# A change to a kernel

A Trainium2 kernel in raw Bass. Each change is traced through the code before it is run; then its result is given, and at the end why.

## The inputs

From the reference program:

~~~python
D_MODEL = 1024
BATCH = 1
SEQ = 1024
DEPTH = 1
N_META = 16
NORM_EPS = 1e-6
RWKV_HEADS = 16
RWKV_HEAD_DIM = 64
RWKV_WIDTH = RWKV_HEADS * RWKV_HEAD_DIM
DECAY_LORA = 64
AAA_LORA = 64
GATE_LORA = 128
RWKV_GN_EPS = 64e-5
RWKV_COLS = 3 * RWKV_WIDTH + DECAY_LORA + AAA_LORA + GATE_LORA
DIFF_HEADS = 8
DIFF_HEAD_DIM = 64
DIFF_V_DIM = 2 * DIFF_HEAD_DIM
DIFF_QK_WIDTH = DIFF_HEADS * 2 * DIFF_HEAD_DIM
DIFF_V_WIDTH = DIFF_HEADS * DIFF_V_DIM
DIFF_COLS = 2 * DIFF_QK_WIDTH + DIFF_V_WIDTH
ROPE_THETA = 500000.0
ROPE_DIM = DIFF_HEAD_DIM // 4
Q_BLOCK = 128
GATE_COLS = 2 * D_MODEL
IN_COLS = RWKV_COLS + DIFF_COLS + GATE_COLS
N_GROUPS = 4
EXPERTS_PER_GROUP = 8
N_EXPERTS = N_GROUPS * EXPERTS_PER_GROUP
TOP_K = 2
EXPERT_FF = 512
MOE_BLOCK = 128
kernel_name = 'hybrid_rwkv7_diffattn_hmoe'
~~~

The reference program's inputs, by name, type and shape:

~~~text
x: float32 [1, 1024, 1024]
meta_tokens: float32 [16, 1024]
norm1_w: float32 [1, 1024]
w_in: float32 [1, 1024, 8448]
rwkv_mu: float32 [1, 3328]
rwkv_w0: float32 [1, 1024]
rwkv_w2: float32 [1, 64, 1024]
rwkv_a0: float32 [1, 1024]
rwkv_a2: float32 [1, 64, 1024]
rwkv_g2: float32 [1, 128, 1024]
rwkv_k_k: float32 [1, 1024]
rwkv_k_a: float32 [1, 1024]
rwkv_r_k: float32 [1, 16, 64]
rwkv_ln_w: float32 [1, 1024]
rwkv_ln_b: float32 [1, 1024]
q_norm_w: float32 [1, 64]
k_norm_w: float32 [1, 64]
lambda_q1: float32 [1, 64]
lambda_k1: float32 [1, 64]
lambda_q2: float32 [1, 64]
lambda_k2: float32 [1, 64]
diff_subln_w: float32 [1, 128]
w_branch_rwkv: float32 [1, 1024, 1024]
w_branch_diff: float32 [1, 1024, 1024]
w_out: float32 [1, 1024, 1024]
norm2_w: float32 [1, 1024]
router_group_w: float32 [1, 1024, 4]
router_group_b: float32 [1, 4]
router_expert_w: float32 [1, 1024, 32]
router_expert_b: float32 [1, 32]
expert_w_gate: float32 [1, 32, 1024, 512]
expert_w_up: float32 [1, 32, 1024, 512]
expert_w_down: float32 [1, 32, 512, 1024]
~~~

## The kernel

This version passes the check below. Parts that the changes do not touch are left out, as marked.

~~~python
import math
from contextlib import ExitStack
import numpy as np
import concourse.bass as bass
from concourse import mybir
F32 = mybir.dt.float32
F32R = mybir.dt.float32r
I32 = mybir.dt.int32
BF16 = mybir.dt.bfloat16
U32 = mybir.dt.uint32
ALU = mybir.AluOpType
ACT = mybir.ActivationFunctionType
AX = mybir.AxisListType
META, SEQ, D = 16, 1024, 1024
T = META + SEQ
TT = 104
NT = T // TT
KD = D // 128
EPS = 1e-6
RH, RD = 16, 64
LW, LA, LG = 64, 64, 128
RWKV_COLS = 3 * D + LW + LA + LG
RT = RWKV_COLS // 128
GT = 2 * D // 128
DH, DD = 8, 64
DIFF_COL = RWKV_COLS
GATE_COL = RWKV_COLS + 3 * D
ROPE, THETA = DD // 4, 500000.0
OPEN = 16
CP = 348
TP = 3 * CP
# ... lines 32 to 34 left out
    def __init__(self, eng, sem, start=0):
        self.eng, self.sem, self.n = eng, sem, start
# ... lines 37 to 46 left out
    def sem(name, first=OPEN):
        sems.append((nc.alloc_semaphore(name), first))
        return sems[-1][0]
# ... lines 50 to 57 left out
def constants(nc, c):
    with ExitStack() as st:
        sb, ps, sem, begin = scope(nc, st)
# ... lines 61 to 63 left out
        def _(pool):
# ... lines 65 to 67 left out
            nc.gpsimd.affine_select(out=c.ident[:], in_=c.ident[:], compare_op=ALU.not_equal, fill=1.0,
                                    base=0, pattern=[[-1, 128]], channel_multiplier=1).then_inc(zeroed, 1)
            pool.wait_ge(zeroed, 3 + OPEN)
def norm1(nc, c):
    with ExitStack() as st:
        sb, ps, sem, begin = scope(nc, st)
# ... lines 74 to 88 left out
        def _(pool):
            for x in (c.uH, c.uL):
                nc.gpsimd.memset(x[:, :, T:TP].bitcast(F32), 0.0).then_inc(padded, 1)
# ... lines 92 to 95 left out
        def _(sp):
            sp.dma_start(h[0:META, 0, :], c.meta_tokens).then_inc(h_in[0], 16)
            sp.dma_start(h[META:TT, 0, :], c.x[0, 0:TT - META, :]).then_inc(h_in[0], 16)
            sp.dma_start(w[:], c.norm1_w.to_broadcast([TT, D])).then_inc(w_in, 16)
            for t in range(1, NT):
                sp.dma_start(h[:, t, :], c.x[0, t * TT - META:(t + 1) * TT - META, :]).then_inc(h_in[t], 16)
# ... lines 102 to 107 left out
        def _(act):
# ... lines 109 to 115 left out
            for t in range(NT):
# ... lines 117 to 119 left out
                nc.scalar.copy(wide(c.uH, t), turned(t)).then_inc(high, 1)
# ... lines 121 to 147 left out
NF = RH // 2
NP = 10
MU_R, MU_K, MU_V, W0, A0, K_K, K_A, R_K, LN_W, LN_B = range(NP)
KAP, RHAT, BHAT, KHAT, VAL, BONUS, GATED = range(7)
DECAY = math.exp(-0.5)
def project_recurrent(nc, c):
# ... lines 154 to 159 stand in the diff
        wL = sb("pf_wL", [128, 2, KD, 128], F32R)
        xs = sb("pf_xs", [128, 2, TP + 1])
        xo = sb("pf_xo", [128, 2, TP])
        lo = sb("pf_lo", [128, 2, T])
        mk = sb("pf_mk", [128, T])
        mr = sb("pf_mr", [128, T])
        v = sb("pf_v", [128, T])
        sw = sb("pf_sw", [128, T])
        a = sb("pf_a", [128, 2, T])
        run = sb("pf_run", [128, T])
        P = sb("pf_P", [128, T])
        Pp = sb("pf_Pp", [128, T])
        Pi = sb("pf_Pi", [128, T])
        kn = sb("pf_kn", [128, T])
        kk = sb("pf_kk", [128, T])
        b_ = sb("pf_b", [128, T])
        kp = sb("pf_kp", [128, T])
        bon = sb("pf_bon", [128, T])
        g = sb("pf_g", [128, T])
# ... lines 179 to 181 left out
        par = sb("pf_par", [128, NP, NF])
        rest = sb("pf_rest", [128, 4, NF])
# ... lines 184 to 189 left out
        acc = ps("pf_acc", [128, 2, 3, 512])
        wide = ps("pf_wide", [128, 2, 512])
        w_ready = [sem(f"pf_w_ready{s}") for s in range(2)]
        high = [sem(f"pf_high{s}") for s in range(2)]
# ... lines 194 to 200 stand in the diff
        wa_in, g2_in = [sem(f"pf_wa_in{z}") for z in range(2)], [sem(f"pf_g2_in{z}") for z in range(2)]
        KINDS = ("wa", "g", "ss", "bs")
# ... lines 203 to 206 left out
        w_v = c.w_in.rearrange("o (p k) f -> p (o k) f", k=KD)
        block = begin()
# ... lines 209 to 215 stand in the diff
        AC = ["ta", "kk2", "P", "Pp", "Pi"]
        PO = ["kh", "b", "bh"]
        dv = lambda p, name: len(DV) * p + DV.index(name) + 1 + OPEN
        ac = lambda p, name: len(AC) * p + AC.index(name) + 1 + OPEN
        po = lambda p, name: len(PO) * p + PO.index(name) + 1 + OPEN
# ... lines 221 to 228 left out
        def _(pool):
            tt = nc.gpsimd.tensor_tensor
            nc.gpsimd.memset(zero[:], 0.0).then_inc(zeroed, 1)
            for p in range(NF):
# ... lines 233 to 243 left out
        def _(sp):
            row = lambda ap: ap.rearrange("o (f p) -> (o f) p", p=128)
            mu = c.rwkv_mu
            def load(n):
                s = n % 2
                if n >= 2:
                    sp.wait_ge(low[s], n // 2 + OPEN)
                sp.dma_start(w[:, s], w_v[:, :, COLS[n] * 128:COLS[n] * 128 + 128]).then_inc(w_ready[s], 16)
# ... lines 252 to 260 left out
            def store(p, j):
                src, what, done = {KAP: (Pp, prep_dve, dv(p, "kap")), RHAT: (P, prep_dve, dv(p, "rh")),
                                   BHAT: (b_, prep_pool, po(p, "bh")), KHAT: (kh, prep_pool, po(p, "kh")),
                                   VAL: (v, mixed, 3 * p + 5 + OPEN), BONUS: (bon, wide_read["bs"], 3 * p + 3 + OPEN),
                                   GATED: (g, wide_read["g"], 3 * p + 3 + OPEN)}[j]
                sp.wait_ge(what, done)
                sp.dma_start(c.rwD[p, j], src[:]).then_inc(stored[j], 16)
            for j, src in enumerate((mu[:, 0:D], mu[:, D:2 * D], mu[:, 2 * D:3 * D], c.rwkv_w0, c.rwkv_a0,
                                     c.rwkv_k_k, c.rwkv_k_a, c.rwkv_r_k.rearrange("o h d -> o (h d)"),
                                     c.rwkv_ln_w, c.rwkv_ln_b)):
                sp.dma_start(rows_[NF * j:NF * j + NF, :], row(src)).then_inc(consts, 16)
            sp.dma_start(rows_[NF * NP:NF * NP + 2, :], row(mu[:, 3 * D:RWKV_COLS])).then_inc(consts, 16)
            load_lora(0)
            load_lora(1)
            for n in range(2, NTILE + 1):
                if n == 8:
# ... lines 277 to 285 stand in the diff
                    if p >= 0 and j == 0:
                        for x in js:
                            store(p, x)
                p, j = pair_of(n - 6)
                if p >= 0 and j == 0 and p + 2 < NF:
# ... lines 291 to 296 stand in the diff
                sp.wait_ge(stored[j], 16 * NF + OPEN)
        @block.tensor
        def _(pe):
            def wide_piece(kind, p, j):
                lo_, hi = PIECES[j]
                if kind == "ss":
                    if j == 0:
                        pe.wait_ge(prep_act, ac(p, "kk2"))
                    if j == 2:
                        pe.wait_ge(wide_read["ss"], 3 * p + 1 + OPEN)
                    elif p == 0:
                        pe.wait_ge(wide_read["wa"], 6 + OPEN)
                    else:
                        pe.wait_ge(wide_read["bs"], 3 * (p - 1) + 2 + j + OPEN)
                    last = mm(wide[:, (j + 1) % 2, 0:hi - lo_], ones[:], kn[:, lo_:hi], start=True, stop=True)
                elif kind == "g":
                    if j == 0:
                        pe.wait_ge(g2_in[p % 2], 16 * (p // 2) + 16 + OPEN)
                        pe.wait_ge(lora, 2 + OPEN)
                    pe.wait_ge(wide_read["g"], 3 * p + 1 + OPEN) if j == 2 else pe.wait_ge(wide_read["ss"], 3 * p + 2 + j + OPEN)
                    last = mm(wide[:, j % 2, 0:hi - lo_], g2[:, p % 2, :], lo[:, 1, lo_:hi], start=True, stop=True)
                elif kind == "wa":
                    if j == 0:
                        pe.wait_ge(wa_in[p % 2], 32 * (p // 2) + 32 + OPEN)
                        if p == 0:
                            pe.wait_ge(par_read, 2 + OPEN)
                            pe.wait_ge(lora, 1 + OPEN)
                        else:
                            pe.wait_ge(wide_read["g"], 3 * p + OPEN)
                    else:
                        pe.wait_ge(wide_read["wa"], 6 * p + 2 * j + OPEN)
                    for h in range(2):
                        last = mm(wide[:, h, 0:hi - lo_], wa[half(h), p % 2, :], lo[half(h), 0, lo_:hi], start=True, stop=True)
                else:
                    if j == 0:
                        pe.wait_ge(prep_dve, dv(p, "rk"))
                        pe.wait_ge(wide_read["wa"], 6 * p + 12 + OPEN) if p + 1 < NF else pe.wait_ge(wide_read["g"], 3 * p + 3 + OPEN)
                    if j == 2:
                        pe.wait_ge(wide_read["bs"], 3 * p + 1 + OPEN)
                    last = mm(wide[:, j % 2, 0:hi - lo_], ones[:], rk[:, lo_:hi], start=True, stop=True)
                last.then_inc(wide_done[kind], 1)
            FILL = ({2: ("wa", 0, 0), 4: ("wa", 0, 1), 6: ("wa", 0, 2)},
                    {0: ("bs", -1, 0), 1: ("bs", -1, 1), 3: ("bs", -1, 2), 5: ("ss", 0, 0), 6: ("ss", 0, 1)},
                    {1: ("ss", 0, 2), 3: ("g", 0, 0), 4: ("g", 0, 1), 6: ("g", 0, 2)})
            def multiply(n):
                s = n % 2
                p, slot = pair_of(n)
                pe.wait_ge(low[s], n // 2 + 1 + OPEN)
                if n >= 2:
                    pe.wait_ge(evicted, n - 1 + OPEN)
                for k in range(KD):
                    for j, (ww, uu) in enumerate(((wH, c.uH), (wH, c.uL), (wL, c.uH))):
# ... lines 349 to 366 stand in the diff
            if n >= 2:
                act.wait_ge(product[s], n // 2 + OPEN)
            nc.scalar.copy(wH[:, s], w[:, s]).then_inc(high[s], 1)
        @block.scalar
        def _(act):
            def evict(n):
                s = n % 2
# ... lines 374 to 381 stand in the diff
                for j, (lo_, hi) in enumerate(PIECES):
                    act.wait_ge(wide_done["wa"], 3 * p + j + 1 + OPEN)
# ... lines 384 to 407 left out
            def squares(p):
                act.wait_ge(mixed, 3 * p + 3 + OPEN)
                nc.scalar.activation(kn[:], mk[:], ACT.Square, scale=q(K_K, p)).then_inc(prep_act, 1)
            def gate(p):
                for j, (lo_, hi) in enumerate(PIECES):
# ... lines 413 to 415 left out
                    nc.scalar.copy(g[:, lo_:hi], wide[:, j % 2, 0:hi - lo_]).then_inc(wide_read["g"], 1)
# ... lines 417 to 423 left out
            act.wait_ge(par_read, 6 + OPEN)
            act.wait_ge(made, 6 + OPEN)
# ... lines 426 to 432 stand in the diff
                    nc.scalar.activation(lo[0:64, 0, :], lo[0:64, 0, :], ACT.Tanh).then_inc(lora, 1)
                elif n == 1:
                    act.wait_ge(mixed, 2 + OPEN)
                    nc.scalar.activation(lo[:, 1, :], lo[:, 1, :], ACT.Sigmoid).then_inc(lora, 1)
                    decay_and_rate(0)
                elif j == 0:
# ... lines 439 to 441 left out
                elif j == 1:
                    roots(p, (2,))
# ... lines 444 to 449 stand in the diff
            def split_low(n):
                s = n % 2
                dve.wait_ge(high[s], n // 2 + 1 + OPEN)
                tt(wL[:, s], w[:, s], wH[:, s], ALU.subtract).then_inc(low[s], 1)
            def mix(n):
                p, j = pair_of(n)
                dve.wait_ge(evicted, n + 1 + OPEN)
                dst = lo[:, j, :] if p < 0 else (mk, mr, v)[j][:]
                if p > 0 and j == 1:
                    dve.wait_ge(wide_done["bs"], 3 * p + OPEN)
                if p > 0 and j == 2:
                    dve.wait_ge(stored[VAL], 16 * p + OPEN)
                tt(dst, xs[:, n % 2, 0:T], xo[:, n % 2, 0:T], ALU.add).then_inc(mixed, 1)
# ... lines 463 to 472 left out
            def scaled_key(p):
                dve.wait_ge(prep_act, ac(p, "ta"))
                dve.wait_ge(mixed, 3 * p + 3 + OPEN)
                tt(kp[:], kp[:], mk[:], ALU.mult).then_inc(prep_dve, 1)
            def reading(p):
                dve.wait_ge(mixed, 3 * p + 4 + OPEN)
# ... lines 479 to 485 left out
            def recips(p, parts):
# ... lines 487 to 490 left out
                for t in parts:
                    part = slice(t * T // RC, (t + 1) * T // RC)
# ... lines 493 to 501 left out
            def bonus(p, pieces):
                for j in pieces:
                    lo_, hi = PIECES[j]
                    dve.wait_ge(wide_done["bs"], 3 * p + j + 1 + OPEN)
                    if j == 0:
                        dve.wait_ge(mixed, 3 * p + 5 + OPEN)
                        if p > 0:
                            dve.wait_ge(stored[BONUS], 16 * p + OPEN)
                    tt(bon[:, lo_:hi], wide[:, j % 2, 0:hi - lo_], v[:, lo_:hi], ALU.mult).then_inc(wide_read["bs"], 1)
# ... lines 511 to 513 left out
            for h in range(2):
                nc.vector.memset(ones[half(h), half(h)], 1.0).then_inc(made, 1)
                nc.vector.memset(xs[:, h, 0:1], 0.0).then_inc(made, 1)
            split_low(0)
            split_low(1)
            dve.wait_ge(par_turned, 1 + OPEN)
            nc.vector.tensor_copy(par[:], wide[:, 0, 0:NP * NF].rearrange("p (n f) -> p n f", n=NP)).then_inc(par_read, 1)
            nc.vector.tensor_copy(lmu[:, 0], wide[:, 0, NP * NF:NR]).then_inc(par_read, 1)
# ... lines 522 to 526 left out
            ts(rest[:, 3], par[:, K_A], -1.0, 1.0, ALU.mult, ALU.add).then_inc(par_read, 1)
            for n in range(NTILE):
                p, j = pair_of(n)
# ... lines 530 to 536 stand in the diff
                        chunk_sums(0)
                elif j == 0:
                    scaled_key(p)
                    if p > 0:
                        bonus(p - 1, (2,))
                elif j == 1:
                    reading(p)
                    recips(p, (0, 1) if p + 1 < NF else range(RC))
                    if p + 1 == NF:
                        removal(p)
                elif p + 1 < NF:
# ... lines 548 to 552 left out
def project_heads(nc, c):
    NB = 2 * D // 512
    G = 512 // DD
    with ExitStack() as st:
        sb, ps, sem, begin = scope(nc, st)
# ... lines 558 to 570 left out
        stg = sb("ph_stg", [128, 2, 4, T])
        vst = sb("ph_vst", [TT, 2, 512])
        acc = ps("ph_acc", [TT, 2, 512])
# ... lines 574 to 599 left out
        def _(sp):
            for j, src in enumerate((c.q_norm_w, c.k_norm_w)):
                sp.dma_start(nw[:, j, :], src.to_broadcast([TT, DD])).then_inc(tables, 16)
            sp.dma_start(cos[:], c.rope_cos).then_inc(tables, 16)
            sp.dma_start(sin[:], c.rope_sin).then_inc(tables, 16)
            for j in range(2):
                sp.dma_start(c.gw[:, j], w_v[:, :, GATE_COL + 128 * j:GATE_COL + 128 * j + 128]).then_inc(early_in, 16)
# ... lines 607 to 610 left out
        def multiply(pe, b, t, slot, blk=None):
            for k in range(KD):
                if blk is not None:
                    pe.wait_ge(low, KD * blk + k + 1 + OPEN)
                for j, (uu, ww) in enumerate(((c.uH, wH), (c.uH, wL), (c.uL, wH))):
                    last = nc.tensor.matmul(acc[:, slot, :], uu[:, k, t * TT:(t + 1) * TT], ww[:, b, k, :],
                                            start=(k == 0 and j == 0), stop=(k == KD - 1 and j == 2))
            last.then_inc(product, 1)
        def split_high(act, b, blk, k):
            if k == 0:
                act.wait_ge(w_ready, 16 * blk + OPEN)
            nc.scalar.copy(wH[:, b, k], w[:, k]).then_inc(high, 1)
        def split_low(dve, b, blk, k):
            dve.wait_ge(high, KD * blk + k + 1 + OPEN)
            nc.vector.tensor_tensor(wL[:, b, k], w[:, k], wH[:, b, k], ALU.subtract).then_inc(low, 1)
        @block.tensor
        def _(pe):
# ... lines 628 to 635 left out
            for x in range(QK + U):
# ... lines 637 to 639 left out
                elif x >= QK + 2:
# ... lines 641 to 645 left out
        def _(act):
            def stage(x):
# ... lines 648 to 652 left out
                nc.scalar.copy(stg[:, b, :, t * TT:(t + 1) * TT],
# ... lines 654 to 659 left out
            for x in range(QK):
# ... lines 661 to 663 left out
                nc.scalar.activation(sq[:, s, :], acc[:, s, :], ACT.Square).then_inc(sq_done, 1)
# ... lines 665 to 672 left out
            for u in range(U):
# ... lines 674 to 677 left out
                nc.scalar.copy(vst[:, u % 2, :], acc[:, u % 2, :]).then_inc(v_copied, 1)
# ... lines 679 to 681 left out
                act.dma_start(c.vD[t, :, b * 512:(b + 1) * 512], vst[:, u % 2, :]).then_inc(v_stored[u % 2], 16)
            for s in range(2):
                act.wait_ge(stored[s], 16 * NI + OPEN)
# ... lines 685 to 695 stand in the diff
                    for u in range(U):
                        s = u % 2
# ... lines 698 to 707 left out
                        ch(nc.vector.tensor_tensor(q3, acc[:, s, :].rearrange("p (g d) -> p g d", g=G),
# ... lines 709 to 712 left out
                        if 1 <= t <= KD:
                            split_low(dve, 1 - b, 2 * i + b + 1, t - 1)
            for k in range(KD):
                split_low(dve, 1, NB + 1, k)
# ... lines 717 to 733 left out
def attention(nc, c):
    with ExitStack() as st:
        sb, ps, sem, begin = scope(nc, st)
        NB = NS + 1
        q = sb("at_q", [128, 2, T])
        k = sb("at_k", [128, 2, T])
# ... lines 740 to 752 left out
        e = sb("at_e", [TS, 2, 2, T])
        a = sb("at_a", [TS, 2, T])
# ... lines 755 to 771 left out
        mixed = sem("at_mixed")
# ... lines 773 to 779 left out
        g_product, g_copied = sem("at_g_product"), sem("at_g_copied")
        g_stored = [sem(f"at_g_stored{s}") for s in range(2)]
# ... lines 782 to 788 stand in the diff
        groups = lambda u: [range(j, min(j + 4, u % NS + 2)) for j in range(0, u % NS + 2, 4)]
        BEFORE = [sum(len(groups(x)) for x in range(u)) for u in range(NU + 1)]
        SECOND = [sum(len(groups(x)) > 1 for x in range(u)) for u in range(NU + 1)]
        ACT_MOVES = [BEFORE[u] - SECOND[u] for u in range(NU + 1)]
        moves = lambda u, g: (moved_dve, SECOND[u] + 1) if g == 1 else (moved_act, ACT_MOVES[u] + g // 2 + 1)
        LONG = lambda u: keys(u) > 1024
        place = lambda u, n: 0 if n == 0 else 3 * 512 - (META if LONG(u) else 0)
        PV, TURN, GATE = 5 * 512, 6 * 512, 7 * 512
        def pieces(u, n):
# ... lines 798 to 804 stand in the diff
                if g >= 2:
                    sp.wait_ge(gw_low, g - 1 + OPEN)
                sp.dma_start(w[:, g % 2], c.w_in.rearrange("o (p k) f -> p (o k) f", k=KD)[:, :, GATE_COL + g * 128:GATE_COL + (g + 1) * 128]).then_inc(gw_in[g % 2], 16)
            def load(h):
                s = h % 2
                if h >= 2:
                    sp.wait_ge(pv_done, NS * (h - 1) + OPEN)
                sp.dma_start(q[:, s, :], c.qkT[h]).then_inc(loaded[s], 16)
                sp.dma_start(k[:, s, :], c.qkT[DH + h]).then_inc(loaded[s], 16)
                rows = c.vD.rearrange("n p d -> (n p) d")[:, h * 128:(h + 1) * 128]
                sp.dma_start(v[0:META, s, 0, :], rows[0:META]).then_inc(loaded[s], 16)
                sp.dma_start(v[:, s, 1:NB, :], rows[META:T].rearrange("(n p) d -> p n d", p=128)).then_inc(loaded[s], 16)
# ... lines 817 to 819 left out
            def store_gate(x):
                sp.wait_ge(g_copied, x + 1 + OPEN)
                sp.dma_start(c.pT[RT + x // 2, :, META + x % 2 * 512:META + (x % 2 + 1) * 512], gev[:, x % 2, :]).then_inc(g_stored[x % 2], 16)
            load(0)
            for j, src in enumerate((c.lambda_q1, c.lambda_k1, c.lambda_q2, c.lambda_k2)):
# ... lines 825 to 834 stand in the diff
                    load(u // NS + 1)
                if u == NU - 2 * NS:
# ... lines 837 to 839 left out
                    sp.dma_start(c.mask4_[:], c.mask4).then_inc(early_in, 16)
                    sp.dma_start(c.maskn_[:], c.maskn).then_inc(early_in, 16)
# ... lines 842 to 848 stand in the diff
            pool.wait_ge(mask_made, 1 + OPEN)
            nc.gpsimd.affine_select(out=maskf[:], in_=maskf[:], compare_op=ALU.is_ge, fill=-3.0e38,
                                    base=0, pattern=[[-1, TS]], channel_multiplier=1).then_inc(mask_made, 1)
        @block.tensor
        def _(pe):
            filled = [0]
            def fill(n):
                for m in range(filled[0], min(filled[0] + n, NG2 * FIRST)):
                    x, step = divmod(m, FIRST)
                    kk, j = divmod(step, 3)
                    g, half = divmod(x, 2)
                    if step == 0:
                        pe.wait_ge(g_copied, x + OPEN)
                        if half == 0:
                            pe.wait_ge(gw_low, g + 1 + OPEN)
                    ww, uu = ((wH, c.uH), (wH, c.uL), (wL, c.uH))[j]
                    last = nc.tensor.matmul(bank[:, GATE:GATE + 512], ww[:, g % 2, kk, :],
                                            uu[:, kk, META + half * 512:META + (half + 1) * 512],
                                            start=(step == 0), stop=(step == FIRST - 1))
                    if step == FIRST - 1:
                        last.then_inc(g_product, 1)
                filled[0] += n
            def score(u, n, p):
# ... lines 872 to 875 left out
                return nc.tensor.matmul(bank[:, at + lo:at + hi], q[half, s, META + t * TS:META + (t + 1) * TS],
# ... lines 877 to 898 left out
            def turn(u, g):
                if g == 0:
                    pe.wait_ge(mixed, u + 1 + OPEN)
# ... lines 902 to 916 left out
            fill(FIRST)
            for u in range(NU + 1):
                more = len(groups(u - 1)) if u else 0
                if u < NU:
# ... lines 921 to 937 stand in the diff
        def _(dve):
            def gate_split(g):
                dve.wait_ge(gw_high, g + 1 + OPEN)
                nc.vector.tensor_tensor(wL[:, g % 2], w[:, g % 2], wH[:, g % 2], ALU.subtract).then_inc(gw_low, 1)
            def gate_out(x):
                dve.wait_ge(g_product, x + 1 + OPEN)
                if x >= 2:
                    dve.wait_ge(g_stored[x % 2], 16 * (x // 2) + OPEN)
                nc.vector.tensor_copy(gev[:, x % 2, :], bank[:, GATE:GATE + 512]).then_inc(g_copied, 1)
# ... lines 947 to 952 left out
            def mix(u):
# ... lines 954 to 959 left out
                nc.vector.scalar_tensor_tensor(out=a[:, s, 0:m], in0=e[:, s, 1, 0:m],
                                               scalar=rel[:, s:s + 1], in1=e[:, s, 0, 0:m],
                                               op0=ALU.mult, op1=ALU.add).then_inc(mixed, 1)
# ... lines 963 to 972 left out
            gate_split(0)
            gate_split(1)
# ... lines 975 to 979 left out
            dve.wait_ge(lam_exp, 1 + OPEN)
            LAMBDA0 = 0.8 - 0.6
# ... lines 982 to 989 stand in the diff
                if u:
# ... lines 991 to 998 stand in the diff
                act.wait_ge(gw_in[g % 2], 16 * (g // 2) + OPEN)
                if g >= 2:
                    act.wait_ge(g_product, 2 * (g - 1) + OPEN)
                nc.scalar.copy(wH[:, g % 2], w[:, g % 2]).then_inc(gw_high, 1)
            def exps(u, n):
                act.wait_ge(maxed, 2 * u + (2 if LONG(u) else n + 1) + OPEN)
                if u >= 2:
                    act.wait_ge(mixed, u - 1 + OPEN)
# ... lines 1007 to 1009 left out
            def move(u, g):
                if g < len(groups(u)):
                    n = 128 * len(groups(u)[g])
                    act.wait_ge(turned, BEFORE[u] + g + 1 + OPEN)
                    nc.scalar.copy(aT[:, 0, 0:n], bank[:, TURN:TURN + n]).then_inc(moved_act, 1)
# ... lines 1015 to 1019 left out
            gate_split(0)
            gate_split(1)
            act.wait_ge(lam_sum, 2 + OPEN)
            nc.scalar.activation(le[:], ls[:], ACT.Exp).then_inc(lam_exp, 1)
            for u in range(NU + 1):
                if u:
                    move(u - 1, 0)
                if u < NU:
                    exps(u, 0)
                    exps(u, 1)
# ... lines 1030 to 1037 stand in the diff
    z = p % 2
    return (c.bk[:, z, 0], BHAT), (c.kr[:, z, 0], KAP), (c.kr[:, z, 1], RHAT), (c.bk[:, z, 1], KHAT), (c.v[:, z], VAL)
def rwkv(nc, c):
    with ExitStack() as st:
        sb, ps, sem, begin = scope(nc, st)
        NC = NT * NF
# ... lines 1044 to 1046 left out
        yw = sb("rw_yw", [128, T])
# ... lines 1048 to 1079 left out
        STEPS = {"pe": (2, 6, 7, 8, 9, 10, 11, 12, 13), "dve": (2, 7, 8, 9, 11, 12, 13),
                 "act": (6, 7, 8, 10, 11, 12), "pool": (6,)}
        at_pe, at_dve, at_act, at_pool = ((lambda ch, n, s=s, x=x: (x[ch % 2], len(s) * (ch // 2) + s.index(n) + 1 + OPEN))
                                          for s, x in ((STEPS["pe"], spe), (STEPS["dve"], sdve), (STEPS["act"], sact), (STEPS["pool"], spool)))
# ... lines 1084 to 1090 left out
        def gn_at(p, name):
            e = GN_MID[name]
            mine = [n for n, k in GN_MID.items() if k == e]
            return gn[e], len(mine) * p + mine.index(name) + 1 + OPEN
# ... lines 1095 to 1118 left out
        for r in range(NR + 1):
            side = []
            d = r - 1 - NT // 2
            if d >= 0 and d % (NT // 2) < 2 and d // (NT // 2) < NF - 1:
                lo_ = 10 * (d % (NT // 2))
                side = [(at - lo_, name) for name, at in SPREAD.items() if lo_ <= at < lo_ + 10]
            slot = -1
            for x in round_(r):
                ORDER.append(x)
                if x[0] == "seq":
                    slot += 1
                    ORDER += [("gn", d // (NT // 2), name) for at, name in side if at == slot]
# ... lines 1131 to 1137 left out
        def _(sp):
            def load(p):
                z = p % 2
                sp.wait_ge(seq_pe, seq_done(NT * (p - 1) - 1, 5))
                for dst, j in recurrent_inputs(c, p):
                    sp.dma_start(dst, c.rwD[p, j]).then_inc(x_in[z], 16)
# ... lines 1144 to 1153 left out
            for p in range(2, NF):
                load(p)
                load_rest(p)
            sp.wait_ge(early_in, 32 + OPEN)
            sp.wait_ge(e_in[(NF - 1) % 2], 32 * (NF // 2) + OPEN)
        @block.tensor
        def _(pe):
# ... lines 1161 to 1171 left out
            def solve(ch, n):
# ... lines 1173 to 1181 left out
                elif n == 6:
# ... lines 1183 to 1186 left out
                elif n == 7:
# ... lines 1188 to 1193 left out
                elif n == 8:
# ... lines 1195 to 1199 left out
                elif n == 9:
# ... lines 1201 to 1204 left out
                elif n == 10:
# ... lines 1206 to 1209 left out
                elif n == 11:
# ... lines 1211 to 1214 left out
                elif n == 12:
# ... lines 1216 to 1220 left out
                elif n == 13:
# ... lines 1222 to 1235 left out
            def seq(ch, q):
# ... lines 1237 to 1250 left out
                elif q == 2:
# ... lines 1252 to 1254 left out
                elif q == 3:
# ... lines 1256 to 1259 left out
                elif q == 4:
# ... lines 1261 to 1289 left out
        def _(act):
            def solve(ch, n):
# ... lines 1292 to 1297 left out
                if n in what:
                    act.wait_ge(*at_pe(ch, n))
                    nc.scalar.copy(*what[n]).then_inc(sact[ln], 1)
            def tokens(ch):
# ... lines 1302 to 1304 left out
                nc.scalar.copy(tok[:, ch % TS4].rearrange("p j d -> p (j d)"), bank[0:TT, 7, 0:384]).then_inc(tok_read, 1)
            def seq(ch, q):
# ... lines 1307 to 1311 left out
                elif q == 2:
                    act.wait_ge(seq_pe, seq_done(ch, 2))
                    nc.scalar.copy(R2[:], bank[0:TT, 6, 128:256]).then_inc(seq_act, 1)
                elif q == 3:
                    act.wait_ge(seq_pe, seq_done(ch, 3))
                    nc.scalar.copy(Uu[:], bank[0:TT, 6, 0:128]).then_inc(seq_act, 1)
                elif q == 5:
# ... lines 1319 to 1321 left out
                    nc.scalar.copy(Y[:, z, 2 * t:2 * t + 2, :].rearrange("p h d -> p (h d)"),
# ... lines 1323 to 1341 left out
        def norm_wide(eng, p, name):
# ... lines 1343 to 1346 left out
            elif name == "sq":
# ... lines 1348 to 1351 left out
            elif name == "nrm":
                eng.wait_ge(*gn_at(p, "rin"))
                ins = eng.tensor_tensor(Yq[:], Y[:, z], over_heads(3), ALU.mult)
            elif name == "add":
# ... lines 1356 to 1358 left out
            else:
                eng.wait_ge(*gn_at(p, "add"))
                ins = eng.tensor_tensor(c.mT[:, p, :], yw[:, META:], g[:, z, META:], ALU.mult)
# ... lines 1362 to 1377 left out
        def _(dve):
# ... lines 1379 to 1386 left out
            def solve(ch, n):
# ... lines 1388 to 1390 left out
                if n in STEPS["dve"] and n != 11:
# ... lines 1392 to 1396 left out
                elif n == 2:
                    tt(Nn[:, ln], bank[0:TT, bx:bx + 2, 0:TT].unsqueeze(1).to_broadcast([TT, 2, 2, TT]),
                       maskn[:].unsqueeze(2).to_broadcast([TT, 2, 2, TT]), ALU.mult).then_inc(sdve[ln], 1)
                elif n in (7, 8, 9):
# ... lines 1401 to 1408 left out
                elif n in (12, 13):
# ... lines 1410 to 1428 left out
            def norm(p, name):
# ... lines 1430 to 1432 left out
                if name[:3] in ("sum", "var"):
# ... lines 1434 to 1436 left out
                    elif name == "var0":
                        dve.wait_ge(*gn_at(p, "sq"))
                    src, j = (Yz, 0) if name[0] == "s" else (Yq, 1)
                    ins = nc.vector.tensor_reduce(gs[:, j, part], src[:, part], AX.X, ALU.add)
                elif name == "mean":
# ... lines 1442 to 1462 left out
NS = SEQ // TS
# ... lines 1464 to 1467 left out
def merge_branches(nc, c):
    with ExitStack() as st:
        sb, ps, sem, begin = scope(nc, st)
# ... lines 1471 to 1498 left out
        NU = 2 * KD
        LAST = NF - 1
# ... lines 1501 to 1507 left out
        normed = lambda name: next((x, names.index(name) + 1 + OPEN) for x, names in
                                   ((n_dve, N_DVE), (n_act, N_ACT), (n_pool, N_POOL), (n_pe, N_PE)) if name in names)
        @block.sync
        def _(sp):
            def load_w(q):
                src = (c.w_branch_rwkv, c.w_branch_diff)[q // KD]
                if q >= 2:
                    sp.wait_ge(w_low, q - 1 + OPEN)
                i = q % KD
                sp.dma_start(w[:, q % 2], src.rearrange("o (k p) f -> p (o k) f", p=128)[:, :, i * 128:(i + 1) * 128]).then_inc(w_in[q % 2], 16)
            def load_g(q):
                if q >= 2:
                    sp.wait_ge(gated, q - 1 + OPEN)
                sp.dma_start(gt[:, q % 2, :], c.pT[RT + q, :, META:]).then_inc(g_in[q % 2], 16)
# ... lines 1522 to 1535 left out
            for q in range(NU):
                if q + 2 < NU:
                    load_w(q + 2)
                if q >= KD:
                    load_wo(q - KD)
                elif q + 2 < NS:
                    load_o(q + 2)
                if q + 2 < NU:
# ... lines 1544 to 1551 left out
        def _(pe):
# ... lines 1553 to 1592 left out
            for q in range(1, NU):
# ... lines 1594 to 1602 left out
        def _(act):
# ... lines 1604 to 1610 left out
            def w_split(q):
# ... lines 1612 to 1614 left out
                nc.scalar.copy(wH[:, q % 2], w[:, q % 2]).then_inc(w_high, 1)
# ... lines 1616 to 1618 left out
            def o_split(t):
                act.wait_ge(o_turned, t + 1 + OPEN)
                act.wait_ge(sw_scaled, 1 + OPEN)
                dst, src = o_views(t, oH)
                nc.scalar.activation(dst, src, ACT.Copy, scale=sw[:]).then_inc(o_high, 1)
            def wo_split(k):
                act.wait_ge(wo_in[k % 2], 16 * (k // 2 + 1) + OPEN)
                act.wait_ge(product, KD + OPEN)
                nc.scalar.copy(yH[:, k, :], stage[:, k % 2, :]).then_inc(wo_high, 1)
            def y_split(k):
                if k == LAST:
                    act.wait_ge(*normed("gate"))
                nc.scalar.copy(yH[:, k, :], c.mT[:, k, :]).then_inc(y_high, 1)
            def turned_out(j):
                a, b = max(META, 4 * j * TT), min(4 * j + 4, NT) * TT
# ... lines 1634 to 1670 left out
        def _(dve):
# ... lines 1672 to 1684 left out
            def o_split(t):
                dve.wait_ge(o_high, t + 1 + OPEN)
                dst, src = o_views(t, oL)
# ... lines 1688 to 1695 left out
            def gate(q):
# ... lines 1697 to 1699 left out
                src = bank[:, 2 * (q % 2):2 * (q % 2) + 2, :]
                g = gt[:, q % 2, :].rearrange("p (n t) -> p n t", n=2)
                split = lambda x: x.rearrange("p (n t) -> p n t", n=2)
                if q < KD:
                    tt(split(c.mT[:, i, :]), src, g, ALU.mult).then_inc(gated, 1)
                else:
                    if q > KD:
                        dve.wait_ge(summed, i + OPEN)
                    tt(split(part[:]), src, g, ALU.mult).then_inc(gated, 1)
# ... lines 1709 to 1713 left out
            def sums(src, j):
                for n in range(2):
                    part_ = slice(NT * n, NT * n + NT)
                    nc.vector.tensor_reduce(gs[:, j, part_], src[:, part_], AX.X, ALU.add).then_inc(n_dve, 1)
# ... lines 1718 to 1733 left out
            tt(c.mT[:, LAST, :], c.mT[:, LAST, :], c.bon[:, LAST % 2, META:], ALU.add).then_inc(n_dve, 1)
            dve.wait_ge(*normed("add"))
            tt(c.mT[:, LAST, :], c.mT[:, LAST, :], c.g[:, LAST % 2, META:], ALU.mult).then_inc(n_dve, 1)
# ... lines 1737 to 1758 left out
def output_and_route(nc, c):
    NR = NG + NE
    with ExitStack() as st:
        sb, ps, sem, begin = scope(nc, st)
# ... lines 1763 to 1895 left out
        def _(act):
            def m_split(t):
                if t >= 2:
                    act.wait_ge(product, t - 1 + OPEN)
                nc.scalar.copy(mH[:, t % 2], c.mT[:, :, t * TS:(t + 1) * TS]).then_inc(m_high, 1)
            def move(t):
                s = t % 2
                act.wait_ge(turned, t + 1 + OPEN)
                nc.scalar.copy(uT[:, s, :].rearrange("p (b n) -> p b n", b=2), bank[:, 4:6, :]).then_inc(moved, 1)
            def keep(t):
                act.wait_ge(logits, t + 1 + OPEN)
                nc.scalar.copy(c.logits[:, t, :], bank[:, 6, 0:NR]).then_inc(kept, 1)
# ... lines 1908 to 1928 left out
def experts(nc, c):
    with ExitStack() as st:
        sb, ps, sem, begin = scope(nc, st)
# ... lines 1932 to 1953 left out
        opened, silu, mixed = sem("ex_opened"), sem("ex_silu"), sem("ex_mixed")
# ... lines 1955 to 1966 left out
        def load(sp, j, s, e):
            sp.dma_start(raw(j, s).rearrange("p (k f) -> p k f", k=KD if j < 2 else FK),
                         expert_weights(c, e)[j]).then_inc(w_in[j][s], 16)
        PR, PC, PI = bank[:, 4, 0:NS * NE], bank[:, 5, 0:NE], bank[:, 6, 0:NB2]
        rooms = [[t[:].rearrange("p s d -> p (s d)"), 0] for t in (x, y)]
        X, Y = 0, 1
# ... lines 1973 to 1978 left out
        el, eq, pre, slot, t1, t2, O = (scratch(X, NS, NE) for _ in range(7))
# ... lines 1980 to 2065 left out
        def gate(pe, s, n, r, w):
            pe.wait_ge(x_low, n + 1 + OPEN)
            pe.wait_ge(mixed, n - 1 + OPEN)
            into_hidden(pe, bank[:, GATE_BANK[s], :], s, r, w)
        def up(pe, s, n, r, w):
            pe.wait_ge(mixed, n + OPEN)
            into_hidden(pe, bank[:, UP_BANK, :], s, r, w)
        def turn_h(pe, n):
            pe.wait_ge(mixed, n + 1 + OPEN)
# ... lines 2075 to 2138 left out
        def _(act):
            def high(j, s, h, r, w, times, free):
# ... lines 2141 to 2143 left out
                nc.scalar.copy(wH[:, w, part], raw(j, s)[:, part]).then_inc(w_high, 1)
            def split(j, s, h, r, w, times):
                high(j, s, h, r, w, times, 2 * (r - 2) + h + 1)
            def move_x(s, n):
                act.wait_ge(x_turned, n + 1 + OPEN)
                nc.scalar.copy(xTH[:, s].rearrange("p (b k) t -> p b (k t)", b=2), bank[:, 0:2, :]).then_inc(x_high, 1)
            def open_gate(s, n, r):
                act.wait_ge(w_used, 2 * r + 2 + OPEN)
                act.wait_ge(mixed, n + OPEN)
                nc.scalar.activation(sg[:], bank[:, GATE_BANK[s], :], ACT.Sigmoid).then_inc(opened, 1)
            def move_h(n):
                act.wait_ge(h_turned, n + 1 + OPEN)
                nc.scalar.copy(hTH[:].rearrange("p k t -> p (k t)"), bank[:, 4, :]).then_inc(h_high, 1)
            def move_y(s, n, times, r):
                act.wait_ge(w_used, 2 * r + 2 + OPEN)
                act.wait_ge(y_out[s], 16 * times + OPEN)
                nc.scalar.copy(y[:, s, :].rearrange("p (o f) -> p o f", o=2), bank[:, 5:7, :]).then_inc(y_moved, 1)
# ... lines 2161 to 2225 left out
        def _(dve):
# ... lines 2227 to 2238 left out
            def mix(s, n, r):
# ... lines 2240 to 2244 left out
                nc.vector.tensor_tensor(hid[:], bank[:, UP_BANK, :], hid[:], ALU.mult).then_inc(mixed, 1)
# ... lines 2246 to 2381 left out
        sb, ps, sem, begin = scope(nc, st)
# ... lines 2383 to 2457 left out
    c.pT = dram("s_pT", [RT + GT, 128, T])
# ... lines 2459 to 2543 left out
~~~

## The check

Each version is built for the chip and then run in the instruction-level simulator with its race detector on. The run must end, and the outputs must be finite and agree with the reference within bounds. A version can fail by a data race, a semaphore race, a deadlock, NaN or inf, wrong values, a read of memory that it has not written, or a refusal by the build. The simulator fills memory that was never written with NaN and refuses most reads of bytes that still belong to an earlier tile.

## Change 1, to the kernel above

~~~diff
--- before.py
+++ after.py
@@ -154,6 +154,7 @@
     with ExitStack() as st:
         sb, ps, sem, begin = scope(nc, st)
         NTILE = 2 + 3 * NF
+        LASTG = NTILE
         NR = NP * NF + 2
         w = c.fw
         wH = sb("pf_wH", [128, 2, KD, 128], F32R)
@@ -194,7 +195,7 @@
         low = [sem(f"pf_low{s}") for s in range(2)]
         product = [sem(f"pf_product{s}") for s in range(2)]
         evicted = sem("pf_evicted")
-        mixed = sem("pf_mixed")
+        mixed, gate_out = sem("pf_mixed"), sem("pf_gate_out")
         zeroed, cleared, head_in = sem("pf_zeroed"), sem("pf_cleared"), sem("pf_head_in")
         consts, par_turned, par_read, made = sem("pf_consts"), sem("pf_par_turned"), sem("pf_par_read"), sem("pf_made")
         lora = sem("pf_lora")
@@ -209,7 +210,8 @@
         half = lambda h: slice(64 * h, 64 * h + 64)
         mm, tr = nc.tensor.matmul, nc.tensor.transpose
         PIECES = ((0, CP), (CP, 2 * CP), (2 * CP, T))
-        COLS = [3 * NF, 3 * NF + 1] + [x for p in range(NF) for x in (NF + p, p, 2 * NF + p)]
+        COLS = ([3 * NF, 3 * NF + 1] + [x for p in range(NF) for x in (NF + p, p, 2 * NF + p)]
+                + [GATE_COL // 128 + GT - 1])
         pair_of = lambda n: divmod(n - 2, 3) if n >= 2 else (-1, n)
         RC = 4
         DV = ["run", "lpr", "kp", "pend", "rh", "rk", "kmax"] + [f"rec{t}" for t in range(RC)] + ["kk", "kap"]
@@ -277,9 +279,8 @@
                     sp.wait_ge(zeroed, 1 + OPEN)
                     for x in range(NE, NBLK):
                         sp.dma_start(c.yD[x * SLOTS:(x + 1) * SLOTS, :], zero[:]).then_inc(cleared, 16)
-                if n < NTILE:
-                    load(n)
-                else:
+                load(n)
+                if n == NTILE:
                     sp.dma_start(c.hw[:], w_v[:, :, DIFF_COL:DIFF_COL + 512]).then_inc(head_in, 16)
                 for k, js in ((4, (KHAT,)), (5, (KAP, RHAT)), (6, (VAL, GATED, BHAT, BONUS))):
                     p, j = pair_of(n - k)
@@ -291,6 +292,9 @@
                     load_lora(p + 2)
             for x in (KHAT, KAP, RHAT, VAL, GATED, BONUS, BHAT):
                 store(NF - 1, x)
+            sp.wait_ge(evicted, LASTG + 1 + OPEN)
+            sp.dma_start(c.pT[RT + GT - 1, :, META:], xs[:, LASTG % 2, 1 + META:1 + T]).then_inc(gate_out, 16)
+            sp.wait_ge(gate_out, 16 + OPEN)
             sp.wait_ge(cleared, 16 * OVER + OPEN)
             sp.wait_ge(head_in, 16 + OPEN)
             for j in range(7):
@@ -349,18 +353,19 @@
                         for x in range(3):
                             last = mm(acc[:, s, x, 0:CP], ww[:, s, k, :], uu[:, k, x * CP:(x + 1) * CP],
                                       start=(k == 0 and j == 0), stop=(k == KD - 1 and j == 2))
-                    if p >= 0 and k in FILL[slot]:
+                    if n == LASTG:
+                        if k in (0, 1, 3):
+                            wide_piece("bs", NF - 1, (0, 1, 3).index(k))
+                    elif p >= 0 and k in FILL[slot]:
                         kind, back, piece = FILL[slot][k]
                         if p + back >= 0:
                             wide_piece(kind, p + back, piece)
                 last.then_inc(product[s], 1)
-            for n in range(NTILE):
+            for n in range(NTILE + 1):
                 multiply(n)
                 if n == 0:
                     pe.wait_ge(consts, 11 * 16 + OPEN)
                     tr(wide[:, 0, 0:NR], rows_[:], c.ident[0:NR, 0:NR]).then_inc(par_turned, 1)
-            for piece in range(3):
-                wide_piece("bs", NF - 1, piece)
         def split_high(act, n):
             s = n % 2
             act.wait_ge(w_ready[s], 16 * (n // 2) + OPEN)
@@ -374,8 +379,11 @@
                 act.wait_ge(product[s], n // 2 + 1 + OPEN)
                 if n >= 2:
                     act.wait_ge(mixed, n - 1 + OPEN)
+                src = acc[:, s, :, 0:CP]
+                if n == LASTG:
+                    nc.scalar.copy(xs[:, s, 1:TP + 1].rearrange("p (n t) -> p n t", n=3), src).then_inc(evicted, 1)
+                    return
                 mine, other = share(n)
-                src = acc[:, s, :, 0:CP]
                 nc.scalar.activation(xs[:, s, 1:TP + 1].rearrange("p (n t) -> p n t", n=3), src, ACT.Identity, scale=mine)
                 nc.scalar.activation(xo[:, s, :].rearrange("p (n t) -> p n t", n=3), src, ACT.Identity, scale=other).then_inc(evicted, 1)
             def decay_and_rate(p):
@@ -426,7 +434,7 @@
             for n in range(NTILE):
                 p, j = pair_of(n)
                 evict(n)
-                if n + 2 < NTILE:
+                if n + 2 <= LASTG:
                     split_high(act, n + 2)
                 if n == 0:
                     act.wait_ge(mixed, 1 + OPEN)
@@ -444,6 +452,7 @@
                     gate(p)
                 elif p + 1 < NF:
                     decay_and_rate(p + 1)
+            evict(LASTG)
         @block.vector
         def _(dve):
             tt, ts, stt = nc.vector.tensor_tensor, nc.vector.tensor_scalar, nc.vector.scalar_tensor_tensor
@@ -530,7 +539,7 @@
                 mix(n)
                 if j == 0 and p > 0:
                     bonus(p - 1, (0, 1))
-                if n + 2 < NTILE:
+                if n + 2 <= LASTG:
                     split_low(n + 2)
                 if p < 0:
                     if n == 1:
@@ -685,11 +694,11 @@
                 act.wait_ge(v_stored[s], 16 * (U // 2) + OPEN)
         @block.vector
         def _(dve):
+            for k in range(KD):
+                split_low(dve, 0, 0, k)
             dve.wait_ge(tables, 64 + OPEN)
             nc.vector.tensor_scalar(nw[:, 0, :], nw[:, 0, :], DD ** -0.5, None, ALU.mult).then_inc(scaled, 1)
             dve.wait_ge(scaled, 1 + OPEN)
-            for k in range(KD):
-                split_low(dve, 0, 0, k)
             for part in range(2):
                 with dve.Fori(part * (NI // 2), (part + 1) * (NI // 2)) as i:
                     ch = Chain(dve, vec, 2 * U * i)
@@ -782,7 +791,8 @@
         early_in = sem("at_early_in")
         block = begin()
         NU = DH * NS
-        NG2 = 2 * GT
+        GA = GT - 1
+        NG2 = 2 * GA
         keys = lambda u: META + (u % NS + 1) * TS
         block_of = lambda j: slice(0, META) if j == 0 else slice(META + (j - 1) * TS, META + j * TS)
         rows_of = lambda j: META if j == 0 else TS
@@ -798,7 +808,13 @@
             cut = META if n == 1 and LONG(u) else 512
             edges = [0] + list(range(cut, keys(u), 512)) + [keys(u)]
             return list(zip(edges, edges[1:]))
-        FIRST, PER = 3 * KD, 3 * KD // 2
+        FIRST = 3 * KD
+        STEPS = lambda u: 4 if u % NS < NS - 3 else 3
+        FILLED = [FIRST + 3 * sum(STEPS(v) for v in range(u)) for u in range(NU + 1)]
+        made_by = lambda x: next(u for u in range(NU + 1) if FILLED[u] >= FIRST * (x + 1))
+        OUT_AT = {made_by(x): x for x in range(NG2)}
+        SPLIT_AT = {made_by(2 * g - 3): g for g in range(2, GA)}
+        LOAD_AT = {u - 2: g for u, g in SPLIT_AT.items()}
         @block.sync
         def _(sp):
             def load_w(g):
@@ -825,10 +841,10 @@
                 sp.dma_start(lams[:, j, :], src.to_broadcast([TS, DD])).then_inc(tables, 16)
             load(1)
             for u in range(NU + 1):
-                if u % 2 == 0 and u // 2 < NG2:
-                    store_gate(u // 2)
-                if u % 4 == 0 and u // 4 + 2 < GT:
-                    load_w(u // 4 + 2)
+                if u in OUT_AT:
+                    store_gate(OUT_AT[u])
+                if u in LOAD_AT:
+                    load_w(LOAD_AT[u])
                 if u >= 1:
                     store(u - 1)
                 if u % NS == 1 and 1 < u // NS + 1 < DH:
@@ -842,7 +858,7 @@
             sp.wait_ge(early_in, 16 * 12 + OPEN)
             for s in range(2):
                 sp.wait_ge(stored[s], 16 * NU // 2 + OPEN)
-                sp.wait_ge(g_stored[s], 16 * GT + OPEN)
+                sp.wait_ge(g_stored[s], 16 * GA + OPEN)
         @block.gpsimd
         def _(pool):
             nc.gpsimd.memset(maskf[:], 0.0).then_inc(mask_made, 1)
@@ -921,17 +937,17 @@
                     scores(u)
                 if u:
                     turn(u - 1, 0)
-                fill(PER // 3)
+                fill(STEPS(u))
                 if u:
                     times(u - 1, 0)
                 if more > 1:
                     turn(u - 1, 1)
-                fill(PER // 3)
+                fill(STEPS(u))
                 if more > 1:
                     times(u - 1, 1)
                 if more > 2:
                     turn(u - 1, 2)
-                fill(PER // 3)
+                fill(STEPS(u))
                 if more > 2:
                     times(u - 1, 2)
         @block.vector
@@ -982,8 +998,8 @@
             ch(nc.vector.tensor_tensor(nlam[:], le[:, 1:2], le[:, 0:1], ALU.subtract))
             ch(nc.vector.tensor_scalar(nlam[:], nlam[:], -LAMBDA0, None, ALU.add))
             for u in range(NU + 1):
-                if u % 2 == 0 and u // 2 < NG2:
-                    gate_out(u // 2)
+                if u in OUT_AT:
+                    gate_out(OUT_AT[u])
                 if u < NU:
                     maximum(u, 0)
                     maximum(u, 1)
@@ -991,8 +1007,8 @@
                     move(u - 1)
                 if u < NU:
                     mix(u)
-                if u % 4 == 2 and u // 4 + 2 < GT:
-                    gate_split(u // 4 + 2)
+                if u in SPLIT_AT:
+                    gate_split(SPLIT_AT[u])
         @block.scalar
         def _(act):
             def gate_split(g):
@@ -1030,8 +1046,8 @@
                 if u:
                     move(u - 1, 2)
                     out(u - 1)
-                if u % 4 == 2 and u // 4 + 2 < GT:
-                    gate_split(u // 4 + 2)
+                if u in SPLIT_AT:
+                    gate_split(SPLIT_AT[u])
 SUB = 13
 GN_EPS = 64e-5
 def recurrent_inputs(c, p):
~~~

### Trace

1. The diff, in order.
 - project_recurrent: `LASTG = NTILE` (26), semaphore `pf_gate_out`, one more entry in `COLS`.
 - Its SP: `load(26)`, then `c.hw` at n == 26, and a store of `xs` to `c.pT[RT + GT - 1]`.
 - Its PE: `multiply(26)`, with the last three "bs" pieces inside it. ACT and DVE: splits up to tile 26 and `evict(LASTG)`.
 - project_heads: the first `split_low` loop moves ahead of the `tables` wait.
 - attention: `GA` = 15, `NG2` = 30, uneven `STEPS`, tables `FILLED`, `OUT_AT`, `SPLIT_AT`, `LOAD_AT`, and a smaller final `g_stored` count.

2. Is the new column tile the right one? `GATE_COL` = 3328 + 3072 = 6400, so the entry is 50 + 15 = 65, the last of the 66 column blocks. Attention used to make it as g = 15 and store it raw at `c.pT[RT + x // 2]`. `evict(26)` is a plain copy with token t at `xs` column 1 + t, and the store takes `1 + META:1 + T`, 1024 columns, into `META:`. Shapes and values match.

3. Does the weight path for tile 26 order itself? `load(26)` waits `low[0]` >= 13 + OPEN, which is tile 24's `split_low`, so `w[:, 0]` is free. `split_high(26)` runs on ACT at n = 24, waits `w_ready[0]` for the 13th load and `product[0]` >= 13 + OPEN, so tile 24's matmuls have left `wH` and `wL`. `split_low(26)` waits `high[0]` >= 14 + OPEN. `multiply(26)` waits `low[0]` >= 14 and `evicted` >= 25, which frees acc slot 0. All these counts are reached.

4. Can the "bs" pieces inside `multiply(26)` stall? Piece 0 waits "rk" of p = 7 (DVE, n = 24) and `wide_read["g"]` >= 24, and `gate(7)` stands in ACT's n = 24. Piece 2, at k = 3, waits `wide_read["bs"]` >= 22, the DVE bonus piece 0, which needs `mixed` >= 26 and `stored[BONUS]` >= 112. The former comes from mix(25) after evict(25); the latter from SP at n = 26, after `load(26)`. None needs `product` of tile 26. Banks: acc fills six, wide two, and a piece targets a wide slot only after its reader's count.

5. `evict(26)` overwrites `xs[:, 0]`. It waits `mixed` >= 25 + OPEN, so mix(24), the last reader of that slot, is done. SP waits `evicted` >= 27 + OPEN before the store, and `gate_out` after it. The operand is PSUM read by ScalarE into SBUF, which the Trainium skill's PSUM page allows.

6. project_heads: `split_low(dve, 0, 0, k)` waits only `high`, which ACT raises from its own split. `nw` is still scaled after `tables` and waited through `scaled`. Those ACT lines are left out; the printed helper needs only `w_ready`. No printed dependence on `scaled` stands in that path.

7. Attention totals. NS = 8, NU = 64. `STEPS` is 4 for u % 8 < 5 and 3 otherwise: 29 per head, times three fills, 87 matmuls per head. `FILLED[64]` = 24 + 696 = 720 = 24 * 30, so all thirty halves are made, and `made_by(29)` = 64. No iteration adds more than 12, so `OUT_AT` keys are distinct. The end wait 16 * 15 per slot matches fifteen stores each.

8. Are the copies early enough for the next fill? In `fill`, step 0 of half x does `pe.wait_ge(g_copied, x + OPEN)`, so all halves below x must be copied. DVE copies x at the start of iteration `made_by(x)`, when `FILLED[u]` >= 24(x + 1). First trips: `FILLED` is 24, 36, 48, 60, 72, so x = 0, 1, 2 go at u = 0, 2, 4, exactly on the boundary, as the even schedule always did.
 At u = 6, `FILLED` = 93. The first fill takes 93 to 95, finishing x = 3; step 96 falls in the second fill and waits for a copy that DVE issues at u = 7. DVE must first leave iteration 6: `move(5)` handles group 1, which needs `turn(5, 1)`. PE issues that turn before the second fill, so this trip passes.

9. What if the boundary falls inside the first fill? That needs `FILLED[u]` mod 24 = 21 with `STEPS` = 4. Head starts are 24 + 87h, with residues 0, 15, 6, 21, 12, 3, 18, 9. Head 3 gives `FILLED[24]` = 24 + 261 = 285, residue 21, and `STEPS(24)` = 4. The first fill of u = 24 issues m = 285, 286, 287 and then 288. m = 288 is x = 12, step 0: PE waits `g_copied` >= 12 + OPEN, which includes the copy of x = 11.

10. Who makes that copy? x = 11 needs 288; `FILLED[24]` = 285 and `FILLED[25]` = 297, so `OUT_AT[25]` = 11. DVE reaches it only after its iteration 24: `maximum(24, ...)`, `move(23)`, `mix(24)`. Unit 23 has 23 % 8 = 7, nine blocks, groups of 4, 4 and 1. `moves(u, 1)` names `moved_dve`, so DVE copies group 1 out of the bank after `turn(23, 1)`. The body of DVE's `move` is left out, but its data comes from that turn.

11. Where is `turn(23, 1)`? PE's iteration 24 reads `turn(u - 1, 0)`, `fill(STEPS(u))`, `times(u - 1, 0)`, `if more > 1: turn(u - 1, 1)`. It stands behind the fill where PE waits. PE waits for DVE's `gate_out(11)`; DVE sits in `move(23)` waiting for a turn that PE has not issued. ACT and SP supply neither. The ring is closed on every schedule. The old `fill(4)` with `FILLED` = 24 + 12u crossed boundaries only at iteration starts.

12. A second place: u = 28 has `FILLED` = 285 + 48 = 333, residue 21, four steps, and groups(27) has two groups, so it has the same shape. At u = 57 the residue is 21 too, but groups(56) is a single group and DVE has no second move.

13. Weighing: the recurrent-stage additions close by their counts and the reordering in project_heads is harmless. The attention schedule should stop at unit 24, with PE on `g_copied` and DVE on the turned group. Nothing printed fails earlier, and the cycle does not depend on timing. A hang is forecast.

Verdict before the run: it deadlocks (chance of passing: 4 in 100).

### Result

The version deadlocked.

~~~text
DeadlockException: Deadlock detected!
simulate(): machine quiescent with 9 timeline(s) still parked — deadlock:
  Core 0: DVE waits for PE, PE waits for DVE.
  The program has branches, so an instruction said to be still to come may never run.
  Core 0: DVE is stuck at I-9934 (TensorCopy, kernel.py:983): at_turned (Sem113) is 56 and must be >= 57. PE I-8271 (Matmult, kernel.py:919) would add 1, but comes 10 instructions after I-8260, where PE is stuck; 71 more instructions would add to it.
  Core 0: PE is stuck at I-8260 (EventSemaphore, just before kernel.py:881): at_g_copied (Sem125) is 27 and must be >= 28. DVE I-9944 (TensorCopy, kernel.py:962) would add 1, but comes 6 instructions after I-9934, where DVE is stuck; 18 more instructions would add to it.
  Core 0: ACT is stuck at I-10744 (TensorCopy, kernel.py:1030): at_turned (Sem113) is 56 and must be >= 58. PE I-8271 (Matmult, kernel.py:919) would add 1, but comes 10 instructions after I-8260, where PE is stuck; 71 more instructions would add to it.
  Core 0: PL is stuck at I-11230 (EventSemaphore, just before kernel.py:56): barrier_Pool_Activation_PE_DVE_SP_gather (Sem96) is 0 and must be >= 4. ACT I-11221 (Drain, just after kernel.py:1035) would add 1, but comes 301 instructions after I-10744, where ACT is stuck; 43 more instructions would ad
~~~

## Trying a fix

Steps 9 to 11 found it: PE lacks `at_g_copied` 28 (12 + OPEN) at m = 288; DVE lacks `at_turned` 57 (39 + 2 + OPEN), `turn(23, 1)`. The first `fill(STEPS(u))` must stop at the boundary, for u = 28 too; its spare step can follow that turn.

~~~diff
--- before.py
+++ after.py
@@ -938,10 +938,10 @@
                 if u:
                     turn(u - 1, 0)
-                fill(STEPS(u))
+                fill(3)
                 if u:
                     times(u - 1, 0)
                 if more > 1:
                     turn(u - 1, 1)
-                fill(STEPS(u))
+                fill(2 * STEPS(u) - 3)
                 if more > 1:
                     times(u - 1, 1)
~~~

Every `FILLED[u]` is a multiple of 3, so a first fill of three cannot cross inside itself. Totals stay 12 or 9, so the tables hold. A crossing in the second fill finds `turn(u - 1, 1)` issued. The split tables add no ring: at `made_by(x)` at most 9 + 12 of 24 steps are filled, so no crossing shares that iteration. The remaining risk is a left-out wait in `move` or `mix`, or a later fault that the hang hid. Chance of passing: 88 in 100.

The patched version passed the check.

The pass bears out the ring of steps 9 to 11, and u = 28 now runs too. The patch cures the fault: all engines keep their waits, the unit totals and tables stay, and one step moves behind `turn(u - 1, 1)`. Where `STEPS(u)` is 4, it gives up one filler matmul between `turn(u - 1, 0)` and `times(u - 1, 0)`. No other printed place needs mending. The try's remark that no crossing shares the iteration `made_by(x)` is too wide: a crossing can stand at its very start, as at u = 2, where `FILLED[2]` = 48 and m = 48 is step 0 of x = 2. That step needs only the copy with which DVE opens the iteration and a low split issued earlier, so it adds no ring. The patched version was not run on a chip.

## Why change 1 failed

The rule comes from the code's in-order waits: a wait for the copy of a finished half may stand in PE's order only behind every PE instruction that DVE needs, directly or through another engine, before it issues that copy. Before the change, 12 steps per unit on top of 24 put each boundary at an iteration start, where the copy is DVE's first act. The cycle does not depend on timing, so a chip would hang too (not run).

The trace in hindsight. Steps 9 to 11 decided it, and the message matched both ends of their ring.

Step 10 rested on DVE's left-out `move` body; the message confirms the wait on `at_turned`. Step 6 rested on left-out ACT lines; the patched version keeps that reordering and passes.

Step 12's second place, u = 28, was never reached in the failing run. The patched version runs it with the boundary in the second fill, behind `turn(27, 1)`. The additions judged in steps 2 to 5 remain in the patched version, as does the attention schedule's total of step 7.

To carry over. When filler matmuls are redistributed among fixed slots of a software pipeline, list every point where the running count crosses a buffer boundary. Check that, before it frees the buffer, the freeing engine needs nothing that the issuing engine places after the crossing.
